# A change to a kernel

A Trainium2 kernel in raw Bass for eight cores. Each change is traced through the code before it is run; then its result is given, and at the end why.

## The inputs

From the reference program:

~~~python
D_MODEL = 1024
BATCH = 1
SEQ = 512
DEPTH = 1
D_MIX = D_MODEL
M_HEADS = 4
M_DH = D_MODEL // 8
M_WIDTH = M_HEADS * M_DH
CONV_W = 4
CHUNK = 64
A_HEADS = 8
A_DH = D_MODEL // 16
A_WIDTH = A_HEADS * A_DH
IDX_HEADS = 8
IDX_DH = 64
TOPK_MAX = 256
Q_BLOCK = 128
P_HEADS = 8
N_KEYS = 128
N_EXPERTS = N_KEYS * N_KEYS
P_DK = 128
P_TOPK = 16
P_TOK_BLOCK = 128
EPS = 1e-6
_COL_SIZES = (M_WIDTH, M_WIDTH, M_WIDTH, M_WIDTH, M_HEADS, M_HEADS,
              A_WIDTH, A_DH, A_DH, IDX_HEADS * IDX_DH, IDX_DH, IDX_HEADS)
D_IN = 4 * M_WIDTH + 2 * M_HEADS + A_WIDTH + 2 * A_DH + IDX_HEADS * IDX_DH + IDX_DH + IDX_HEADS
F_GATE_OFFSET = 4 * M_WIDTH + M_HEADS
kernel_name = "hymba_mlstm_dsa_peer_block"
_drawn_inputs = setup_inputs
def setup_inputs(seed: int = 0) -> dict:
    key = jax.random.key(seed)
    ks = jax.random.split(key, 20)
    f32 = jnp.float32
    D = D_MODEL
    nrm = lambda k, s: jax.random.normal(k, s, f32)
    x = nrm(ks[0], (BATCH, SEQ, D))
    c = nrm(ks[1], (BATCH, D))
    w_ada = nrm(ks[2], (DEPTH, D, 6 * D)) * (0.5 * D ** -0.5)
    b_ada = nrm(ks[3], (DEPTH, 6 * D)) * 0.02
    norm1_g = 1.0 + 0.02 * nrm(ks[4], (DEPTH, D))
    w_in = nrm(ks[5], (DEPTH, D, D_IN)) * D ** -0.5
    f_bias = jnp.linspace(3.0, 6.0, M_HEADS, dtype=f32)
    b_in = (0.02 * nrm(ks[6], (DEPTH, D_IN))).at[:, F_GATE_OFFSET:F_GATE_OFFSET + M_HEADS].add(f_bias)
    conv_qk = nrm(ks[7], (DEPTH, CONV_W, 2 * M_WIDTH)) * CONV_W ** -0.5
    out_norm_m = 1.0 + 0.02 * nrm(ks[8], (DEPTH, M_WIDTH))
    out_norm_a = 1.0 + 0.02 * nrm(ks[9], (DEPTH, A_WIDTH))
    w_out = nrm(ks[10], (DEPTH, D_MIX, D)) * D_MIX ** -0.5
    norm2_g = 1.0 + 0.02 * nrm(ks[11], (DEPTH, D))
    w_peer_q = nrm(ks[12], (DEPTH, D, P_HEADS * P_DK)) * D ** -0.5
    peer_sub_keys = nrm(ks[13], (DEPTH, P_HEADS, 2, N_KEYS, P_DK // 2)) * (P_DK // 2) ** -0.5
    peer_u = nrm(ks[14], (DEPTH, N_EXPERTS, D)) * D ** -0.5
    peer_v = nrm(ks[15], (DEPTH, N_EXPERTS, D)) * P_HEADS ** -0.5
    final_g = 1.0 + 0.02 * nrm(ks[16], (D,))
    return {"x": x, "c": c, "w_ada": w_ada, "b_ada": b_ada, "norm1_g": norm1_g,
            "w_in": w_in, "b_in": b_in, "conv_qk": conv_qk, "out_norm_m": out_norm_m,
            "out_norm_a": out_norm_a, "w_out": w_out, "norm2_g": norm2_g,
            "w_peer_q": w_peer_q, "peer_sub_keys": peer_sub_keys, "peer_u": peer_u,
            "peer_v": peer_v, "final_g": final_g}
def setup_inputs(seed=0):
    import zlib
    import numpy as np
    out = dict(_drawn_inputs(seed))
    spreads = {}
    factors = {'norm1_g': 4.634,
     'out_norm_m': 79.053,
     'out_norm_a': 49.317,
     'norm2_g': 25.204,
     'final_g': 26.175}
    for name, (base, spread) in spreads.items():
        noise = np.random.default_rng([zlib.crc32(name.encode()), seed]).standard_normal(out[name].shape)
        drawn = base * np.exp(spread * noise) if base else spread * noise
        out[name] = __import__('jax').numpy.asarray(drawn.astype(out[name].dtype))
    for name, factor in factors.items():
        out[name] = (out[name] * factor).astype(out[name].dtype)
    return out
~~~

## The kernel

This version passes the check below. Parts that the changes do not touch are left out, as marked.

~~~python
import concourse.bass as bass
from concourse import mybir
from contextlib import ExitStack
CORES = 8
D = 1024
T = 512
P = 128
KB = D // P
NT = T // P
OWN = T // CORES
OWN0 = T - OWN
CONV_W = 4
WIN0 = OWN0 - 4
WIN = T - WIN0
M_HEADS, M_DH = 4, 128
A_HEADS, A_DH = 8, 64
PAIRS = A_HEADS // 2
# ... lines 18 to 28 left out
C_QA, C_IA, C_MK, C_MISC, C_MQ, C_MO = 64, 72, 73, 77, 78, 82
C_CONVQ, C_CONVK = 86, 102
# ... lines 31 to 37 stand in the diff
    slot = (7, 8, 4, 5, 0, 1, 2, 3)[n - ADA_G1]
    return slot, slot if slot >= 7 else slot + ADA_SLOTS
def ada_round(n):
    before = ada_slot(n)[1]
    return 1 if before is None else ada_round(before) + 1
# ... lines 43 to 49 left out
class Steps:
    def __init__(self, eng, sem):
        self.eng, self.sem, self.n = eng, sem, 0
    def did(self, ins):
        ins.then_inc(self.sem, 1)
        self.n += 1
    def settle(self, back=0):
        if self.n - back > 0:
            self.eng.wait_ge(self.sem, self.n - back)
# ... lines 59 to 61 left out
def build_layer(nc, x_in, cols_in, rows_in, ada_in, w_a, w_qo, w_v, g2_in, wout_in, wq_in, keys_in, experts, out):
    fp32, fp32r, u32 = mybir.dt.float32, mybir.dt.float32r, mybir.dt.uint32
    ALU, ACT, AX = mybir.AluOpType, mybir.ActivationFunctionType, mybir.AxisListType
    BASE = 16512
    def at(name, shape, offset, dt=fp32):
        size = 4
        for n in shape[1:]:
            size *= n
        assert BASE + offset + size <= 229344, (name, offset, size)
        return nc.alloc_sbuf_tensor_at(name, shape, dt, offset=BASE + offset)
    x = at("x", [P, KB, T], 0)
    wa_raw = at("wa_raw", [P, WA_SLOTS, WA], 16384)
    wa_hi = at("wa_hi", [P, 2, SPLIT_A], 37888, fp32r)
    wa_lo = at("wa_lo", [P, 2, SPLIT_A], 44032, fp32r)
# ... lines 76 to 82 stand in the diff
    prob = at("prob", [P, PAIRS, T], 18432)
    ada_side = at("ada_side", [P, SIDE_SLOTS, D], 26624)
    ring = at("ring", [P, BASE_RING, 2 * D], 0)
    A1 = 66560
    hs_hi = at("hs_hi", [P, KB, T], A1, fp32r)
    hs_lo = at("hs_lo", [P, KB, T], A1 + 16384, fp32r)
    x_sq = at("x_sq", [P, KB, T], A1 + 16384)
    wq = at("wq", [P, PAIRS, KB, 256], A1)
    ring_more = at("ring_more", [P, RING - BASE_RING, 2 * D], A1)
    ada_wide = at("ada_wide", [P, WIDE_SLOTS, D], A1 + 8192)
    A2 = A1 + 32768
    scaled = at("scaled", [P, 2, T], A2)
    row_src = at("row_src", [1, R_G2], A2 + 4096)
    ada_early = at("ada_early", [P, ADA_SLOTS - ADA_RING, D], A2 + 12288)
    wout = at("wout", [P, KB, D], A2)
    wg2 = at("wg2", [P, KB, D], A2)
    A3 = A2 + 32768
# ... lines 100 to 110 stand in the diff
    g2_bc = at("g2_bc", [P, D // 2], A3 + 4096)
    fg_bc = at("fg_bc", [P, D // 2], A3 + 8192)
    dot_junk = at("dot_junk", [P, 2, D], A3 + 12288)
    y_end = at("y_end", [P, D // 2], A3 + 20480)
    A4 = A3 + 26624
    qa = at("qa", [P, A_HEADS, OWN], A4)
    ia = at("ia", [P, T], A4 + 2048)
    misc = at("misc", [P, NT, P], A4 + 4096)
    zk = at("zk", [P, M_HEADS, T], A4 + 6144)
    v_aug = at("v_aug", [P, NT, M_HEADS, M_DH + 1], A4 + 14336)
# ... lines 121 to 131 stand in the diff
    h_own = at("h_own", [P, KB, WIN], A4 + 38048)
    x2 = at("x2", [P, KB, OWN], A4 + 40224)
    wv_hi = at("wv_hi", [P, WV_SLOTS, T], A4 + 40224, fp32r)
# ... lines 135 to 154 left out
    def packer(start, end):
        free = [start]
        def small(name, shape, dt=fp32):
            n = 4
            for k in shape[1:]:
                n *= k
            n = (n + 31) // 32 * 32
            free[0] += n
            assert free[0] <= end, name
            return at(name, shape, free[0] - n, dt)
        return small
    small = packer(A4 + 50464, 229344 - BASE)
    cols = small("cols", [P, C_END])
    ident = small("ident", [P, P])
# ... lines 169 to 179 left out
    g1 = small("g1", [P, KB])
    amp2 = small("amp2", [P, KB])
    sh2 = small("sh2", [P, KB])
    idx_w = small("idx_w", [P, PAIRS])
    best8 = small("best8", [P, 8])
    s_max = small("s_max", [P, PAIRS])
# ... lines 186 to 194 stand in the diff
    best_u = late("best_u", [P, 2, P_TOPK], u32)
    best_f = late("best_f", [P, 2, P_TOPK])
    top = late("top", [P, PAIRS, P_TOPK])
# ... lines 198 to 214 left out
    bank = [nc.alloc_psum_tensor(f"bank{i}", [P, 512], fp32) for i in range(8)]
# ... lines 216 to 220 left out
    gate_bank, value_bank, num_bank = bank[1], bank[6], bank[2:4]
    att_bank, hm_bank, proj_bank, sum_bank = bank[0], bank[1], [bank[2], bank[7]], bank[5]
# ... lines 223 to 226 left out
    ROW_W, ROW_L, ROW_MX, ROW_B = range(4)
    W_SCALE = float(M_DH) ** -0.5
    ctx = ExitStack()
    with ctx:
        names = {}
        def S(name):
            if name not in names:
                names[name] = ctx.enter_context(nc.semaphore(name))
            return names[name]
        block = ctx.enter_context(nc.Block())
        def ring_full(eng, n):
            eng.wait_ge(S(f"ring_in{n % RING}"), 16 * (n // RING + 1))
        def ring_slot(n):
            slot = n % RING
            return ring[:, slot, :] if slot < BASE_RING else ring_more[:, slot - BASE_RING, :]
# ... lines 242 to 267 stand in the diff
        blocks = [4 * half + j for j in range(4) for half in range(2)]
        def ada_full(eng, n):
            eng.wait_ge(S(f"ada_in{ada_slot(n)[0]}"), 16 * ada_round(n))
        @block.sync
        def _(sp):
            for k in range(4):
                sp.dma_start(x[:, 2 * k:2 * k + 2, :], x_in[:, 2 * k:2 * k + 2, :]).then_inc(S(f"xq_in{k}"), 16)
            def ada_load(n):
                slot, before = ada_slot(n)
                if before is not None:
# ... lines 278 to 288 stand in the diff
                sp.dma_start(wa_raw[:, kb % WA_SLOTS, :], w_a[kb]).then_inc(S(f"wa_in{kb % WA_SLOTS}"), 16)
            def wqo_load(kb):
                if kb >= WQO_SLOTS:
                    sp.wait_ge(S("qo_done"), kb - WQO_SLOTS + 1)
                sp.dma_start(wqo_raw[:, kb % WQO_SLOTS, :], w_qo[kb]).then_inc(S(f"wqo_in{kb % WQO_SLOTS}"), 16)
            def wv_load(kb):
                if kb >= WV_RAW:
                    sp.wait_ge(S("wv_low"), kb - WV_RAW + 1)
                sp.dma_start(wv_raw[:, kb % WV_RAW, :], w_v[kb]).then_inc(S(f"wv_in{kb % WV_RAW}"), 16)
            def wout_load(k):
                if k == 0:
                    sp.wait_ge(S("h_low"), KB)
                    sp.wait_ge(S("h_own"), KB)
                    sp.wait_ge(S("ada_used"), ADA_G1 + 4)
                sp.dma_start(wout[:, 2 * k:2 * k + 2, :], wout_in[:, 2 * k:2 * k + 2, :]).then_inc(S("wout_in"), 16)
# ... lines 304 to 348 left out
            ada_load(22)
# ... lines 350 to 374 stand in the diff
            sp.wait_ge(S("proj_done"), 1)
            wg2_load(0)
            wg2_load(1)
            sp.wait_ge(S("proj_done"), 3)
            wg2_load(2)
            wg2_load(3)
            sp.dma_start(row_end[:, :], rows_in[:, R_G2:R_END]).then_inc(S("end_in"), 16)
            sp.wait_ge(S("out_ready"), 1)
            sp.dma_start(out, y_end[:, :]).then_inc(S("out_saved"), 16)
            sp.wait_ge(S("out_saved"), 16)
        @block.gpsimd
        def _(pool):
# ... lines 387 to 443 left out
            for n in range(WHOLE):
                pair, k = divmod(n, P_TOPK)
                if k == 0:
                    pool.wait_ge(S("first"), pair + 1)
# ... lines 448 to 470 left out
        def _(act):
# ... lines 472 to 475 left out
            for k in (2, 3):
                act.wait_ge(S(f"xq_in{k // 2}"), 16)
                A(x_sq[:, k, :], x[:, k, :], ACT.Square).then_inc(S("x_sq"), 1)
# ... lines 479 to 481 left out
            for n in range(2):
                A(silu_bc[:, n * 512:(n + 1) * 512], bank[5 + n][:, :], ACT.Silu).then_inc(S("c_bc"), 1)
            A(warm[:, :], ones[:, 0:1], ACT.Sqrt)
            act.wait_ge(S("xq_in3"), 16)
            A(x_sq[:, 6, :], x[:, 6, :], ACT.Square).then_inc(S("x_sq"), 1)
            act.wait_ge(S("mean"), 1)
            A(rstd[:, :], rstd[:, :], ACT.Sqrt).then_inc(S("root"), 1)
            def wa_high(kb):
                act.wait_ge(S(f"wa_in{kb % WA_SLOTS}"), 16 * (kb // WA_SLOTS + 1))
                if kb >= 2:
                    act.wait_ge(S("a_done"), kb - 1)
# ... lines 493 to 499 stand in the diff
                    act.wait_ge(S("v_used"), kb - WV_SLOTS + 1)
                A(wv_hi[:, kb % WV_SLOTS, :], wv_raw[:, kb % WV_RAW, :], ACT.Copy).then_inc(S("wv_high"), 1)
            for kb in range(KB):
                act.wait_ge(S("h_scaled"), kb + 1)
                A(hs_hi[:, kb, :], scaled[:, kb % 2, :], ACT.Identity, bias=sh1[:, kb:kb + 1]).then_inc(S("h_high"), 1)
# ... lines 505 to 510 stand in the diff
                    act.wait_ge(S("idx_added"), p - 1)
                A(relu[:, p % 2, :], idx_bank[p % 2][:, :], ACT.Relu).then_inc(S("idx_relu"), 1)
            def conv_taps(c):
                act.wait_ge(S("zk_masked"), 1)
                if c >= 2:
                    act.wait_ge(S("conv_k"), c - 1)
                    act.wait_ge(S("k_ready"), c - 1)
# ... lines 518 to 521 left out
            def conv_silu(c):
                act.wait_ge(S("conv_k"), c + 1)
                A(zk[:, c, :], taps[:, c % 2, 0, :], ACT.Silu).then_inc(S("k_ready"), 1)
            act.wait_ge(S("qa_done"), 1)
            A(qa_tok[:, :], bank[0][:, :], ACT.Copy).then_inc(S("tok_out"), 1)
            value_high(0)
            act.wait_ge(S("qa_done"), 2)
            A(ia[:, :], bank[1][:, :], ACT.Identity, bias=cols[:, C_IA:C_IA + 1]).then_inc(S("a_out"), 1)
            act.wait_ge(S("qa_done"), 3)
            A(zmisc[:, :], bank[6][:, :], ACT.Identity, bias=cols[:, C_MISC:C_MISC + 1]).then_inc(S("a_out"), 1)
# ... lines 532 to 535 left out
            A(misc[:, :, :], bank[6][:, :].rearrange("p (j e) -> p j e", j=NT), ACT.Copy).then_inc(S("misc"), 1)
# ... lines 537 to 542 left out
            act.wait_ge(S("a_done"), KB)
# ... lines 544 to 550 stand in the diff
            own.do(A(rows[:, ROW_MX, :], rows[:, ROW_L, :], ACT.Abs))
            own.do(A(rows[:, ROW_MX, :], rows[:, ROW_MX, :], ACT.Exp, scale=-1.0))
            A(rows[:, ROW_MX, :], rows[:, ROW_MX, :], ACT.Ln, bias=1.0).then_inc(S("soft_f"), 1)
# ... lines 554 to 564 left out
            act.wait_ge(S("qo_done"), KB)
# ... lines 566 to 572 stand in the diff
                ins.then_inc(S("mo_ready"), 1)
            conv_silu(3)
            act.wait_ge(S("conv_q"), 1)
# ... lines 576 to 582 stand in the diff
                A(v_aug[:, j, :, 0:M_DH], mv_bank[j][:, :].rearrange("p (h d) -> p h d", h=M_HEADS), ACT.Copy
                  ).then_inc(S("mv_out"), 1)
            def att_exp(p):
                act.wait_ge(S("s_masked"), p + 1)
                A(prob[:, p, :], prob[:, p, :], ACT.Exp, bias=s_neg[:, p:p + 1], scale=A_DH ** -0.5,
                  accum_out=s_sum[:, p:p + 1]).then_inc(S("p_ready"), 1)
# ... lines 589 to 600 left out
            act.wait_ge(S("root"), 1)
# ... lines 602 to 620 stand in the diff
            act.wait_ge(S("sq_sum"), 2)
            A(rstd2[:, :], sum_bank[:, 0:OWN], ACT.Sqrt, scale=1.0 / D, bias=eps[:, :]).then_inc(S("root"), 1)
# ... lines 623 to 648 left out
            A(silu_rep[:, :, :], silu_c[:, :].unsqueeze(2).broadcast_to([P, KB, OWN]), ACT.Copy).then_inc(S("c_rep"), 1)
# ... lines 650 to 655 left out
            for n in range(SLOTS):
# ... lines 657 to 670 left out
                A(diag[:, n % 2, :], half_sum[:, 0:OWN], ACT.Copy, scale=coef[:, n:n + 1]).then_inc(S("diag"), 1)
            own.do(A(warm[:, :], ones[:, 0:1], ACT.Sqrt))
            for k, c in enumerate(quarters):
                act.wait_ge(S("y_end"), k + 1)
                A(dot_junk[:, 0, c], y_end[:, c], ACT.Square, accum_out=y_ms[:, k:k + 1]).then_inc(S("y_sq"), 1)
            act.wait_ge(S("sq_sum"), 3)
            A(y_rs[:, :], sum_bank[:, 0:1], ACT.Sqrt, scale=1.0 / D, bias=eps[:, :]).then_inc(S("root"), 1)
        @block.vector
        def _(dve):
# ... lines 680 to 683 left out
            def inverse_root(n, ms, rs):
                V.tensor_scalar(rs, ms, 1.0 / D, EPS, ALU.mult, ALU.add).then_inc(S("mean"), 1)
                dve.wait_ge(S("root"), n + 1)
                own.do(V.reciprocal(rs, rs))
            def ada_sum(n):
                if n < ADA_DVE:
                    ada_full(dve, n)
# ... lines 691 to 697 stand in the diff
            def shift_and_scale(kb):
                n = 2 * kb
                if kb > 1:
                    ada_sum(n)
                if kb > 0:
                    ada_sum(n + 1)
                dve.wait_ge(S("ada_used"), n + 2)
# ... lines 705 to 717 left out
            V.tensor_tensor(x_sq[:, 2, :], x_sq[:, 0, :], x_sq[:, 2, :], ALU.add).then_inc(S("x_sq_dve"), 1)
            dve.wait_ge(S("xq_in2"), 16)
# ... lines 720 to 723 left out
            V.tensor_tensor(x_sq[:, 6, :], x_sq[:, 6, :], x_sq[:, 7, :], ALU.add).then_inc(S("x_sq_dve"), 1)
# ... lines 725 to 736 left out
            for kb in range(KB):
# ... lines 738 to 740 left out
                V.scalar_tensor_tensor(out=scaled[:, kb % 2, :], in0=x[:, kb, :], scalar=amp1[:, kb:kb + 1],
                                       in1=bank[7][:, :], op0=ALU.mult, op1=ALU.mult).then_inc(S("h_scaled"), 1)
# ... lines 743 to 753 left out
                if kb == 0:
# ... lines 755 to 761 stand in the diff
            ada_sum(16)
            ada_sum(17)
            dve.wait_ge(S("tok_tr"), 1)
            V.tensor_tensor(qa[:, :, :], bank[0][:, :].rearrange("p (h t) -> p h t", h=A_HEADS),
                            cols[:, C_QA:C_QA + A_HEADS].unsqueeze(2).broadcast_to([P, A_HEADS, OWN]), ALU.add
# ... lines 767 to 773 left out
            for p in range(PAIRS):
# ... lines 775 to 778 left out
                else:
                    dve.wait_ge(S("idx_added"), p)
                    ins = V.scalar_tensor_tensor(out=score[:, :], in0=relu[:, p % 2, :], scalar=w, in1=score[:, :],
                                                 op0=ALU.mult, op1=ALU.add)
                ins.then_inc(S("idx_added"), 1)
# ... lines 784 to 827 left out
            dve.wait_ge(S("qo_done"), KB)
            own.do(V.tensor_tensor(zq[:, :, :], mq_bank[:, 0:M_HEADS * WIN].rearrange("p (c t) -> p c t", c=M_HEADS),
                                   cols[:, C_MQ:C_MQ + M_HEADS].unsqueeze(2).broadcast_to([P, M_HEADS, WIN]), ALU.add))
# ... lines 831 to 843 stand in the diff
            def masked(p):
                dve.wait_ge(S("logits"), p + 1)
                own.do(V.tensor_tensor_reduce(out=prob[:, p, :], in0=logit_bank[p % 2][:, :], in1=score[:, :], scale=1.0,
                                              scalar=-3.0e38, op0=ALU.add, op1=ALU.max, accum_out=s_max[:, p:p + 1]))
                V.tensor_scalar(s_neg[:, p:p + 1], s_max[:, p:p + 1], -A_DH ** -0.5, None, ALU.mult
                                ).then_inc(S("s_masked"), 1)
# ... lines 850 to 856 stand in the diff
                V.scalar_tensor_tensor(out=sdec[:, 2 * b:2 * b + 2, :, :].rearrange("p j h t -> p (j h t)"),
# ... lines 858 to 901 stand in the diff
            own.do(V.tensor_tensor(att_sq[:, :, :], att[:, :, :], att[:, :, :], ALU.mult))
            own.do(V.reduce_sum(o_rs[:, :], att_sq[:, :, :], AX.X))
            V.scalar_tensor_tensor(out=o_rs[:, :], in0=o_rs[:, :], scalar=1.0 / A_DH, in1=s_sum[:, :], op0=ALU.mult,
                                   op1=ALU.add).then_inc(S("heads_mean"), 1)
            dve.wait_ge(S("heads_root"), 2)
# ... lines 907 to 916 stand in the diff
            own.did(V.tensor_tensor(sh2[:, :], ada_acc[:, ADA_DVE:], cols[:, C_SH2:C_SH2 + KB], ALU.add))
# ... lines 918 to 920 left out
            own.did(V.tensor_tensor(column(amp2[:, :]), turned, column(cols[:, C_SC2:C_SC2 + KB]), ALU.add))
            own.settle()
# ... lines 923 to 938 stand in the diff
                V.tensor_tensor(four(x2_amp[:, :, :]), four(x2[:, :, :]), amp.unsqueeze(3).broadcast_to([P, 2, 2, OWN]),
# ... lines 940 to 942 left out
            def peer_input(b):
# ... lines 944 to 946 left out
                V.tensor_tensor(h2d[:, k, :, :], x2_normed[:, k, :].unsqueeze(2).broadcast_to(doubled),
                                sh2[:, k].unsqueeze(2).unsqueeze(3).broadcast_to(doubled), ALU.add).then_inc(S("h2_ready"), 1)
# ... lines 949 to 956 left out
            def experts(p, n, new):
                dve.wait_ge(S("first"), p + 1)
# ... lines 959 to 961 left out
                wide = [P, n, n]
# ... lines 963 to 996 left out
            def route(p):
                dve.wait_ge(S("s_out"), p + 1)
                s = lambda a: s12[:, p, a, :]
                for k in range(2):
# ... lines 1001 to 1008 left out
                    if k == 0:
# ... lines 1010 to 1013 left out
                        V.tensor_copy(expert[:, p, 0:1], expert_f[:, 0:1]).then_inc(S("first"), 1)
# ... lines 1015 to 1027 left out
            def expert_dots(p, first, end):
                for n in range(p * P_TOPK + first, p * P_TOPK + end):
# ... lines 1030 to 1032 left out
                    V.tensor_tensor_reduce(out=dot_junk[:, n % 2, :], in0=ring_slot(n)[:, 0:D], in1=h2_tok[:, :],
                                           scale=1.0, scalar=0.0, op0=ALU.mult, op1=ALU.add,
                                           accum_out=dots[:, n:n + 1]).then_inc(S("dot"), 1)
# ... lines 1036 to 1046 left out
            for k, c in enumerate(quarters):
                dve.wait_ge(S("y_done"), k + 1)
                own.do(V.tensor_tensor(y_end[:, c], y_bank[k][:, 0:D // 4], g2_bc[:, c], ALU.mult))
                V.tensor_tensor(y_end[:, c], y_end[:, c], x2_tok[:, c], ALU.add).then_inc(S("y_end"), 1)
# ... lines 1051 to 1055 left out
        def _(pe):
            mm, tr = nc.tensor.matmul, nc.tensor.transpose
# ... lines 1058 to 1063 left out
            def row(b, r):
                mm(bank[b][:, :], ones[0:1, :], row_src[0:1, r:r + 512], start=True, stop=True).then_inc(S("row_bc"), 1)
# ... lines 1066 to 1083 left out
            for j in range(NT):
                ins = mm(bank[7][:, j * P:(j + 1) * P], rstd[:, j:j + 1].broadcast_to([P, P]), ident[:, :], start=True,
                         stop=True)
            ins.then_inc(S("rstd_bc"), 1)
# ... lines 1088 to 1094 stand in the diff
                hi, lo = (lambda c: wa_hi[:, kb % 2, c - IA:c - IA + P]), (lambda c: wa_lo[:, kb % 2, c - IA:c - IA + P])
                pe.wait_ge(S(f"wa_in{kb % WA_SLOTS}"), 16 * (kb // WA_SLOTS + 1))
                pe.wait_ge(S("h_own"), kb + 1)
                for half in range(2):
                    ins = mm(bank[0][below(half), :], h_own[:, kb, WIN - OWN:],
                             wa_raw[:, kb % WA_SLOTS, QA + half * T:QA + (half + 1) * T], start=first, stop=last,
                             skip_group_check=True)
# ... lines 1102 to 1120 left out
            def own_gates(kb):
# ... lines 1122 to 1125 left out
                ins.then_inc(S("qo_done"), 1)
# ... lines 1127 to 1168 left out
            pe.wait_ge(S("idx_added"), PAIRS)
            mm(bank[0][:, :], half_sum[:, :], score[:, :], start=True, stop=True).then_inc(S("idx_sum"), 1)
# ... lines 1171 to 1175 left out
            def gate_columns():
                pe.wait_ge(S("rows_ready"), 1)
# ... lines 1178 to 1184 stand in the diff
                ins.then_inc(S("col_tr"), 1)
# ... lines 1186 to 1206 left out
            def keys_with_queries():
                pe.wait_ge(S("k_ready"), M_HEADS)
# ... lines 1209 to 1220 left out
            def project(first, end, k):
                for kb in range(first, end):
                    for half in range(2):
                        w = wout[:, kb, half * D // 2:(half + 1) * D // 2]
                        ins = mm(proj_bank[k][below(half), 0:D // 4], cat[:, kb, :], w[:, quarters[k]], start=(kb == 0),
# ... lines 1226 to 1239 stand in the diff
            value_product(1)
# ... lines 1241 to 1255 left out
            logits(0)
# ... lines 1257 to 1264 stand in the diff
            pe.wait_ge(S("mv_out"), NT)
# ... lines 1266 to 1284 stand in the diff
            ada_product(4, 8)
# ... lines 1286 to 1292 left out
            project(0, 4, 1).then_inc(S("proj_done"), 1)
# ... lines 1294 to 1298 left out
            for k in range(2):
                project(4, KB, k).then_inc(S("proj_done"), 1)
            for k in range(2):
                pe.wait_ge(S("proj_out"), k + 1)
# ... lines 1303 to 1305 left out
            def square_sums(first, end):
                for kb in range(first, end):
                    pe.wait_ge(S("x2_sq"), kb + 1)
                    ins = mm(sum_bank[:, 0:OWN], ones[:, :], x2_sq[:, kb, :], start=(kb == 0), stop=(kb == KB - 1),
                             skip_group_check=True)
# ... lines 1311 to 1398 left out
def lay_out(inputs):
# ... lines 1400 to 1412 left out
    first = lambda m: np.concatenate([by_head(m), m[:, ik], m[:, ak], m[:, mk], misc(m)], axis=1)
# ... lines 1414 to 1446 left out
    for core in range(CORES):
# ... lines 1448 to 1466 left out
~~~

## The check

Each version is built for the chip and then run in the instruction-level simulator with its race detector on. The run must end, and the outputs must be finite and agree with the reference within bounds. A version can fail by a data race, a semaphore race, a deadlock, NaN or inf, wrong values, a read of memory that it has not written, or a refusal by the build. The simulator fills memory that was never written with NaN and refuses most reads of bytes that still belong to an earlier tile.

## Change 1, to the kernel above

~~~diff
--- before.py
+++ after.py
@@ -31,7 +31,7 @@
 C_OUTM, C_OUTA, C_POS, C_END = 118, 122, 126, 127
 R_C, R_VALID, R_MV, R_G2, R_FG, R_END = 0, 1024, 1536, 2048, 3072, 4096
 ADA_RING, ADA_SLOTS, ADA_G1, ADA_DVE, ADA_ALL = 4, 9, 2 * KB, 3 * KB, 5 * KB
-SIDE_SLOTS, WIDE_SLOTS = 4, 6
+SIDE_SLOTS, WIDE_SLOTS = 5, 6
 def ada_slot(n):
     if n < ADA_G1:
         return n % ADA_SLOTS, n - ADA_SLOTS if n >= ADA_SLOTS else None
@@ -76,7 +76,6 @@
     ada_raw = at("ada_raw", [P, ADA_RING, D], 50176)
     rows = at("rows", [4, 4, T], 0)
     taps = at("taps", [P, 2, CONV_W, T], 10240)
-    x_own = at("x_own", [P, KB, OWN], 8192)
     zmisc = at("zmisc", [P, T], 8192)
     decay = at("decay", [P, NT, M_HEADS, OWN], 10240)
     sdec = at("sdec", [P, NT, M_HEADS, OWN], 14336)
@@ -100,11 +99,12 @@
     wqo_raw = at("wqo_raw", [P, WQO_SLOTS, WQO], A3)
     wv_raw = at("wv_raw", [P, WV_RAW, T], A3 + 12288)
     wv_lo = at("wv_lo", [P, WV_SLOTS, T], A3 + 20480, fp32r)
+    ada_late = at("ada_late", [P, D], A3 + 8192)
     qtap = at("qtap", [P, CONV_W, M_HEADS, OWN], A3)
     prob_t = at("prob_t", [P, 2, NT, P], A3 + 4096)
-    num = at("num", [OWN, M_HEADS, M_DH + 1], A3 + 12288)
-    hm = at("hm", [OWN, M_HEADS, M_DH], A3 + 14368)
-    hm_sq = at("hm_sq", [OWN, M_HEADS, M_DH], A3 + 16416)
+    num = at("num", [P, 2, M_DH + 1], A3 + 12288)
+    hm = at("hm", [P, 2, M_DH], A3 + 14368)
+    hm_sq = at("hm_sq", [P, 2, M_DH], A3 + 16416)
     proj = at("proj", [P, D // 2], A3 + 16416)
     cat = at("cat", [P, KB, OWN], A3 + 18464)
     x2_tok = at("x2_tok", [P, D // 2], A3)
@@ -121,11 +121,12 @@
     zq = at("zq", [P, M_HEADS, WIN], A4 + 22592)
     qc = at("qc", [P, M_HEADS, OWN], A4 + 23680)
     mo = at("mo", [P, M_HEADS, OWN], A4 + 24704)
+    x_own = [at("x_own_low", [P, 4, OWN], A4 + 37024), at("x_own_high", [P, 4, OWN], A4 + 30880)]
     mo_tok = at("mo_tok", [P, 2 * P], A4 + 24704)
     causal = at("causal", [P, T], A4 + 25728)
     valid1 = at("valid1", [P, 1 + T], A4 + 27776)
     valid, valid_before = valid1[:, 1:], valid1[:, 0:T]
-    mv_bias = at("mv_bias", [P, T], A4 + 29856)
+    mv_half = at("mv_half", [P, 2, M_DH], A4 + 29856)
     score = at("score", [P, T], A4 + 31904)
     qa_tok = at("qa_tok", [P, T], A4 + 31904)
     relu = at("relu", [P, 2, T], A4 + 33952)
@@ -186,9 +187,9 @@
     s_neg = small("s_neg", [P, PAIRS])
     s_sum = small("s_sum", [P, PAIRS])
     o_rs = small("o_rs", [P, PAIRS])
-    emm = small("emm", [OWN, M_HEADS])
-    den = small("den", [OWN, M_HEADS])
-    hrs = small("hrs", [OWN, M_HEADS])
+    emm = small("emm", [P, 2])
+    den = small("den", [P, 2])
+    hrs = small("hrs", [P, 2])
     wcol = small("wcol", [P, NT, M_HEADS])
     late = packer(A4 + 22592, A4 + 25728)
     best = late("best", [P, 2, P_TOPK])
@@ -242,26 +243,21 @@
         def ada_chunk(n):
             slot = ada_slot(n)[0]
             return ada_raw[:, slot, :] if slot < ADA_RING else ada_early[:, slot - ADA_RING, :]
+        FIRST_WIDE, FIRST_RAW = SIDE_SLOTS + 1, SIDE_SLOTS + 1 + WIDE_SLOTS
         def ada_block(m):
-            if m < ADA_RING:
-                return ada_raw[:, m, :]
-            if m < ADA_RING + SIDE_SLOTS:
-                return ada_side[:, m - ADA_RING, :]
-            if m < ADA_RING + SIDE_SLOTS + WIDE_SLOTS:
-                return ada_wide[:, m - ADA_RING - SIDE_SLOTS, :]
-            return ada_side[:, m - ADA_RING - SIDE_SLOTS - WIDE_SLOTS, :]
-        def block_sem(m):
-            if m < ADA_RING + SIDE_SLOTS:
-                return f"ada_in{m}"
-            wide = m - ADA_RING - SIDE_SLOTS
-            return f"ada_in{ADA_SLOTS - 1 + wide // 2}" if wide < WIDE_SLOTS else block_sem(ADA_RING + wide - WIDE_SLOTS)
-        def block_round(m):
-            if m < ADA_RING + SIDE_SLOTS:
-                return ada_round({0: 20, 1: 21, 2: 22, 3: 23, 4: 18, 5: 19, 6: 15, 7: 16}[m]) + 1
-            wide = m - ADA_RING - SIDE_SLOTS
-            if wide >= WIDE_SLOTS:
-                return block_round(ADA_RING + wide - WIDE_SLOTS) + 1
-            return ada_round(17) + 1 if wide < 2 else 1
+            if m < SIDE_SLOTS:
+                return ada_side[:, m, :]
+            if m < FIRST_WIDE:
+                return ada_late[:, :]
+            return ada_wide[:, m - FIRST_WIDE, :] if m < FIRST_RAW else ada_raw[:, m - FIRST_RAW, :]
+        block_in = {0: ("ada_in4", 4), 1: ("ada_in5", 4), 2: ("ada_in6", 3), 3: ("ada_in7", 3), 4: ("ada_in8", 3),
+                    5: ("wa_in0", 4), 6: ("wa_in1", 4), 8: ("wa_in2", 3), 10: ("wqo_in2", 3),
+                    12: ("ada_in0", 4), 13: ("ada_in1", 4), 14: ("ada_in2", 4), 15: ("ada_in3", 4)}
+        def block_load_sem(m):
+            return S(block_in[m][0])
+        def block_full(eng, m):
+            sem, loads = block_in[m - m % 2 if FIRST_WIDE <= m < FIRST_RAW else m]
+            eng.wait_ge(S(sem), 16 * loads)
         quarters = [slice(0, D // 4), slice(D // 4, D // 2)]
         below = lambda k: slice(k * OWN, (k + 1) * OWN)
         mo_turned = lambda c: mo_bank[:, (2 + c % 2) * P + c // 2 * OWN:(2 + c % 2) * P + (c // 2 + 1) * OWN]
@@ -278,11 +274,11 @@
                     sp.wait_ge(S("ada_used"), before + 1)
                 sp.dma_start(ada_chunk(n), ada_in[n]).then_inc(S(f"ada_in{slot}"), 16)
             def block_load(m):
-                sp.dma_start(ada_block(m), ada_in[ADA_DVE + m]).then_inc(S(block_sem(m)), 16)
+                sp.dma_start(ada_block(m), ada_in[ADA_DVE + m]).then_inc(block_load_sem(m), 16)
             def block_pair(m):
-                wide = m - ADA_RING - SIDE_SLOTS
+                wide = m - FIRST_WIDE
                 sp.dma_start(ada_wide[:, wide:wide + 2, :], ada_in[ADA_DVE + m:ADA_DVE + m + 2].rearrange("n p d -> p n d")
-                             ).then_inc(S(block_sem(m)), 16)
+                             ).then_inc(block_load_sem(m), 16)
             def wa_load(kb):
                 if kb >= WA_SLOTS:
                     sp.wait_ge(S("a_done"), kb - WA_SLOTS + 1)
@@ -350,25 +346,22 @@
             ada_load(23)
             wout_load(2)
             wout_load(3)
-            for m in range(4, 8):
+            for m in range(FIRST_WIDE):
                 block_load(m)
             sp.wait_ge(S("v_done"), NT)
+            block_pair(6)
             block_pair(8)
             block_pair(10)
-            block_pair(12)
             sp.dma_start(wq[:, 0, :, :], wq_in[0]).then_inc(S("xq_in0"), 16)
-            for m in range(4):
-                sp.wait_ge(S("ada_used"), ADA_G1 + 5 + m)
-                block_load(m)
-            for m in (14, 15):
-                sp.wait_ge(S("ada_mm"), m - 13)
-                block_load(m)
             for side in range(2):
                 sp.dma_start(keys[64 * side:64 * side + 64, :, :], keys_in[side]).then_inc(S("keys_in"), 16)
-            sp.wait_ge(S("k_ready"), M_HEADS)
-            sp.dma_start(x_own[:, :, :], x_in[:, :, OWN0:]).then_inc(S("x_own_in"), 16)
-            for p in range(1, PAIRS):
-                sp.wait_ge(S("ada_used"), ADA_DVE + 2 * p)
+            for m in range(FIRST_RAW, 2 * KB):
+                sp.wait_ge(S("ada_used"), ADA_G1 + 5 + m - FIRST_RAW)
+                block_load(m)
+            sp.wait_ge(S("ada_mm"), KB)
+            sp.dma_start(wq[:, 1, :, :], wq_in[1]).then_inc(S("xq_in1"), 16)
+            for p in range(2, PAIRS):
+                sp.wait_ge(S("ada_used"), ADA_DVE + 2 * (p - 1))
                 sp.dma_start(wq[:, p, :, :], wq_in[p]).then_inc(S(f"xq_in{p}"), 16)
             def wg2_load(k):
                 sp.dma_start(wg2[:, 2 * k:2 * k + 2, :], g2_in[:, 2 * k:2 * k + 2, :]).then_inc(S("end_in"), 16)
@@ -493,7 +486,10 @@
                 A(wa_hi[:, kb % 2, :], wa_raw[:, kb % WA_SLOTS, IA:], ACT.Copy).then_inc(S("wa_high"), 1)
             act.wait_ge(S("row_bc"), 4)
             A(valid[:, :], bank[3][:, :], ACT.Copy).then_inc(S("row_out"), 1)
-            A(mv_bias[:, :], bank[4][:, :], ACT.Copy).then_inc(S("row_out"), 1)
+            for half in range(2):
+                A(mv_half[below(half), :, :],
+                  bank[4][below(half), :].rearrange("p (b a d) -> p b a d", a=2, d=M_DH)[:, :, half, :], ACT.Copy
+                  ).then_inc(S("row_out"), 1)
             def value_high(kb):
                 act.wait_ge(S(f"wv_in{kb % WV_RAW}"), 16 * (kb // WV_RAW + 1))
                 if kb >= WV_SLOTS:
@@ -505,6 +501,9 @@
                 A(h_own[:, kb, :], scaled[:, kb % 2, WIN0:], ACT.Identity, bias=sh1[:, kb:kb + 1]
                   ).then_inc(S("h_own"), 1)
                 wa_high(kb)
+                if kb == 2:
+                    act.wait_ge(S("xq_in2"), 16)
+                    A(x_own[1][:, :, :], x[:, 4:8, OWN0:], ACT.Copy).then_inc(S("x_own"), 1)
             def idx_relu(p):
                 act.wait_ge(S("idx_dot"), p + 1)
                 if p >= 2:
@@ -544,7 +543,10 @@
             for c in range(1, M_HEADS):
                 keys_out(c)
             value_high(2)
+            act.wait_ge(S("idx_added"), PAIRS)
+            A(x_own[0][:, :, :], x[:, 0:4, OWN0:], ACT.Copy).then_inc(S("x_own"), 1)
             conv_taps(0)
+            act.wait_ge(S("x_own"), 2)
             own.did(A(rows[:, ROW_W, :], zmisc[MI:MI + 4, :], ACT.Copy))
             own.did(A(rows[:, ROW_L, :], zmisc[MF:MF + 4, :], ACT.Copy))
             own.settle()
@@ -566,7 +568,8 @@
             A(mo_tok[:, :], mo_bank[:, 0:2 * P], ACT.Copy).then_inc(S("tok_out"), 1)
             act.wait_ge(S("col_tr"), 1)
             A(wcol[:, :, :], gate_bank[:, 0:16].rearrange("p (j h) -> p j h", j=NT), ACT.Copy).then_inc(S("wcol"), 1)
-            A(emm[:, :], gate_bank[0:OWN, 16:20], ACT.Copy).then_inc(S("wcol"), 1)
+            for half in range(2):
+                A(emm[below(half), :], gate_bank[below(half), 16 + half:20:2], ACT.Copy).then_inc(S("wcol"), 1)
             act.wait_ge(S("tok_tr"), 2)
             for c in range(M_HEADS):
                 ins = A(mo[:, c, :], mo_turned(c), ACT.Sigmoid, bias=cols[:, C_MO + c:C_MO + c + 1])
@@ -576,7 +579,7 @@
             A(qc[:, :, :], qtap[:, 0, :, :], ACT.Silu).then_inc(S("q_ready"), 1)
             act.wait_ge(S("decay_arg"), 1)
             A(decay[:, :, :, :], decay[:, :, :, :], ACT.Exp).then_inc(S("decay_exp"), 1)
-            act.wait_ge(S("wcol"), 2)
+            act.wait_ge(S("wcol"), 3)
             A(emm[:, :], emm[:, :], ACT.Exp, scale=-1.0).then_inc(S("emm"), 1)
             for j in range(NT):
                 act.wait_ge(S("v_done"), j + 1)
@@ -602,19 +605,21 @@
             A(warm[:, :], ones[:, 0:1], ACT.Sqrt)
             for b in range(2):
                 act.wait_ge(S("num_dot"), b + 1)
-                A(num[:, 2 * b:2 * b + 2, :], num_bank[b][0:OWN, 0:2 * (M_DH + 1)].rearrange("p (h e) -> p h e", h=2),
-                  ACT.Copy).then_inc(S("num_out"), 1)
-            for h in range(M_HEADS):
-                act.wait_ge(S("num_bias"), h + 1)
-                A(hm_sq[:, h, :], num[:, h, 0:M_DH], ACT.Square, accum_out=hrs[:, h:h + 1]).then_inc(S("num_sq"), 1)
+                A(num[:, b, :], num_bank[b][:, 0:M_DH + 1], ACT.Copy).then_inc(S("num_out"), 1)
+            for b in range(2):
+                act.wait_ge(S("num_bias"), b + 1)
+                A(hm_sq[:, b, :], num[:, b, 0:M_DH], ACT.Square, accum_out=hrs[:, b:b + 1]).then_inc(S("num_sq"), 1)
             act.wait_ge(S("heads_mean"), 1)
             A(hrs[:, :], hrs[:, :], ACT.Sqrt).then_inc(S("heads_root"), 1)
             prob_out(2)
             prob_out(3)
+            act.wait_ge(S("heads_mean"), 2)
+            A(o_rs[:, :], o_rs[:, :], ACT.Sqrt).then_inc(S("heads_root"), 1)
             act.wait_ge(S("ada_mm"), KB)
             A(ada_row[:, :], ada_bank[:, 0:2 * P], ACT.Copy).then_inc(S("ada_row"), 1)
-            act.wait_ge(S("heads_mean"), 2)
-            A(o_rs[:, :], o_rs[:, :], ACT.Sqrt).then_inc(S("heads_root"), 1)
+            for k, c in enumerate(quarters):
+                act.wait_ge(S("proj_done"), k + 2)
+                A(proj[:, c], proj_bank[k][:, 0:D // 4], ACT.Copy).then_inc(S("proj_out"), 1)
             for k in range(KB):
                 act.wait_ge(S("x2_ready"), k + 1)
                 A(x2_sq[:, k, :], x2[:, blocks[k], :], ACT.Square).then_inc(S("x2_sq"), 1)
@@ -691,7 +696,7 @@
                     chunk = ada_chunk(n)
                 else:
                     m = n - ADA_DVE + KB
-                    dve.wait_ge(S(block_sem(m)), 16 * block_round(m))
+                    block_full(dve, m)
                     chunk = ada_block(m)
                 V.tensor_tensor_reduce(out=chunk, in0=chunk, in1=silu_bc[:, :], scale=1.0, scalar=0.0, op0=ALU.mult,
                                        op1=ALU.add, accum_out=ada_acc[:, n:n + 1]).then_inc(S("ada_used"), 1)
@@ -755,7 +760,7 @@
                     shift_and_scale(1)
                 own.settle()
                 if kb == 4:
-                    dve.wait_ge(S("row_out"), 2)
+                    dve.wait_ge(S("row_out"), 3)
                     own.do(V.tensor_scalar(causal[:, :], valid[:, :], -1.0, -NEG, ALU.add, ALU.mult))
                     own.do(V.tensor_scalar(causal[:, OWN0:], iota[:, :], cols[:, C_POS:C_POS + 1], NEG, ALU.is_gt,
                                            ALU.mult))
@@ -831,13 +836,14 @@
             before = zq[:, :, 0:WIN - OWN]
             V.tensor_tensor(before, before, valid[:, WIN0:OWN0].unsqueeze(1).broadcast_to([P, M_HEADS, WIN - OWN]), ALU.mult
                             ).then_inc(S("zq_ready"), 1)
-            dve.wait_ge(S("wcol"), 2)
+            dve.wait_ge(S("wcol"), 3)
             dve.wait_ge(S("k_ready"), M_HEADS - 1)
             four = [P, NT, M_HEADS, OWN]
             own.do(V.tensor_tensor(decay[:, :, :, :], wcol[:, :, :].unsqueeze(3).broadcast_to(four),
                                    gate_bank[:, 256:].rearrange("p (h t) -> p h t", h=M_HEADS).unsqueeze(1).broadcast_to(four),
                                    ALU.subtract))
             V.tensor_scalar(decay[:, :, :, :], decay[:, :, :, :], 0.0, None, ALU.min).then_inc(S("decay_arg"), 1)
+            ada_sum(20)
             best_keys(1)
             own.do(V.tensor_scalar(score[:, :], score[:, :], (NEG + TAKEN) / 2, NEG, ALU.is_gt, ALU.mult))
             own.do(V.tensor_tensor(score[:, :], score[:, :], causal[:, :], ALU.add))
@@ -850,7 +856,6 @@
             dve.wait_ge(S("k_ready"), M_HEADS)
             masked(0)
             masked(1)
-            masked(2)
             dve.wait_ge(S("decay_cut"), 1)
             for b in range(2):
                 dve.wait_ge(S("qk_dot"), b + 1)
@@ -858,44 +863,42 @@
                                        in0=dot_bank[b][:, :], scalar=W_SCALE,
                                        in1=decay[:, 2 * b:2 * b + 2, :, :].rearrange("p j h t -> p (j h t)"),
                                        op0=ALU.mult, op1=ALU.mult).then_inc(S("decayed"), 1)
-            ada_sum(20)
+            masked(2)
             ada_sum(21)
             masked(3)
             ada_sum(22)
-            ada_sum(23)
             dve.wait_ge(S("mo_ready"), M_HEADS)
             four_tiles = [P, 4, OWN]
             own.do(V.tensor_tensor(mo[:, :, :], mo[:, :, :], cols[:, C_OUTM:C_OUTM + 4].unsqueeze(2).broadcast_to(four_tiles),
                                    ALU.mult))
-            for h in range(M_HEADS):
-                dve.wait_ge(S("num_out"), h // 2 + 1)
-                V.scalar_tensor_tensor(out=num[:, h, 0:M_DH], in0=mv_bias[0:OWN, h * M_DH:(h + 1) * M_DH],
-                                       scalar=num[:, h, M_DH:], in1=num[:, h, 0:M_DH], op0=ALU.mult, op1=ALU.add
-                                       ).then_inc(S("num_bias"), 1)
+            for b in range(2):
+                dve.wait_ge(S("num_out"), b + 1)
+                V.scalar_tensor_tensor(out=num[:, b, 0:M_DH], in0=mv_half[:, b, :], scalar=num[:, b, M_DH:],
+                                       in1=num[:, b, 0:M_DH], op0=ALU.mult, op1=ALU.add).then_inc(S("num_bias"), 1)
             own.do(V.scalar_tensor_tensor(out=den[:, :], in0=num[:, :, M_DH], scalar=-1.0, in1=num[:, :, M_DH],
                                           op0=ALU.mult, op1=ALU.max))
             dve.wait_ge(S("emm"), 1)
             own.do(V.tensor_tensor(den[:, :], den[:, :], emm[:, :], ALU.max))
             own.do(V.scalar_tensor_tensor(out=den[:, :], in0=den[:, :], scalar=EPS, in1=den[:, :], op0=ALU.mult,
                                           op1=ALU.mult))
-            dve.wait_ge(S("num_sq"), M_HEADS)
+            dve.wait_ge(S("num_sq"), 2)
             V.scalar_tensor_tensor(out=hrs[:, :], in0=hrs[:, :], scalar=1.0 / M_DH, in1=den[:, :], op0=ALU.mult,
                                    op1=ALU.add).then_inc(S("heads_mean"), 1)
             dve.wait_ge(S("p_ready"), PAIRS)
             three = [P, PAIRS, A_DH]
             own.did(V.scalar_tensor_tensor(out=s_sum[:, :], in0=s_sum[:, :], scalar=EPS, in1=s_sum[:, :], op0=ALU.mult,
                                            op1=ALU.mult))
-            heads = [OWN, M_HEADS, M_DH]
+            heads = [P, 2, M_DH]
             dve.wait_ge(S("heads_root"), 1)
             own.do(V.reciprocal(hrs[:, :], hrs[:, :]))
             V.tensor_tensor(hm[:, :, :], num[:, :, 0:M_DH], hrs[:, :].unsqueeze(2).broadcast_to(heads), ALU.mult
                             ).then_inc(S("hm_ready"), 1)
-            ada_sum(24)
+            ada_sum(23)
             doubled = [P, 4, 2, OWN]
             by_tile = lambda b: b[:, 0:256].rearrange("p (a t) -> p a t", a=4)
             dve.wait_ge(S("hm_tr"), 1)
             V.tensor_tensor(cat[:, 0:4, :], by_tile(hm_bank), mo[:, :, :], ALU.mult).then_inc(S("cat"), 1)
-            ada_sum(25)
+            ada_sum(24)
             dve.wait_ge(S("o_dot"), PAIRS)
             heads_o = value_bank[:, 0:PAIRS * A_DH].rearrange("p (a d) -> p a d", a=PAIRS)
             own.do(V.tensor_copy(att[:, :, :], heads_o))
@@ -907,10 +910,12 @@
             own.do(V.reciprocal(o_rs[:, :], o_rs[:, :]))
             V.tensor_tensor(att[:, :, :], att[:, :, :], o_rs[:, :].unsqueeze(2).broadcast_to(three), ALU.mult
                             ).then_inc(S("att_ready"), 1)
+            for n in range(25, 28):
+                ada_sum(n)
             dve.wait_ge(S("att_tr"), 1)
             V.tensor_tensor(cat[:, 4:8, :], by_tile(att_bank),
                             cols[:, C_OUTA:C_OUTA + 4].unsqueeze(2).broadcast_to(four_tiles), ALU.mult).then_inc(S("cat"), 1)
-            for n in range(26, 32):
+            for n in range(28, 32):
                 ada_sum(n)
             dve.wait_ge(S("ada_used"), ADA_DVE + KB)
             own.did(V.tensor_tensor(g1[:, :], ada_acc[:, ADA_G1:ADA_DVE], cols[:, C_G1:C_G1 + KB], ALU.add))
@@ -923,16 +928,13 @@
             own.did(V.tensor_copy(x2_amp[:, :, OWN], sh2[:, :]))
             own.do(V.scalar_tensor_tensor(out=amp2[:, :], in0=amp2[:, :], scalar=1.0, in1=cols[:, C_N2:C_N2 + KB],
                                           op0=ALU.add, op1=ALU.mult))
-            dve.wait_ge(S("x_own_in"), 16)
-            for k, c in enumerate(quarters):
-                dve.wait_ge(S("proj_done"), k + 2)
-                V.tensor_copy(proj[:, c], proj_bank[k][:, 0:D // 4]).then_inc(S("proj_out"), 1)
+            dve.wait_ge(S("x_own"), 2)
             for b in range(2):
                 dve.wait_ge(S("proj_tr"), b + 1)
                 for n in blocks[4 * b:4 * b + 4]:
                     c = n % 2 * P + n // 4 * OWN
                     V.scalar_tensor_tensor(out=x2[:, n, :], in0=turn_bank[b][:, c:c + OWN], scalar=g1[:, n:n + 1],
-                                           in1=x_own[:, n, :], op0=ALU.mult, op1=ALU.add).then_inc(S("x2_ready"), 1)
+                                           in1=x_own[n // 4][:, n % 4, :], op0=ALU.mult, op1=ALU.add).then_inc(S("x2_ready"), 1)
                 dve.wait_ge(S("x2_ready"), 4 * b + 4)
                 four = lambda t: t.rearrange("p (a k) t -> p a k t", a=2)[:, :, 2 * b:2 * b + 2, 0:OWN]
                 amp = amp2[:, :].rearrange("p (a k) -> p a k", a=2)[:, :, 2 * b:2 * b + 2]
@@ -1088,7 +1090,7 @@
             for k in range(2):
                 mm(bank[2][:, 0:256], ident[:, :], x[:, 0, 0:256], start=True, stop=True)
             pe.wait_ge(S("c_bc"), 2)
-            pe.wait_ge(S("row_out"), 2)
+            pe.wait_ge(S("row_out"), 3)
             for kb in range(KB):
                 first, last = kb == 0, kb == KB - 1
                 raw = lambda c: wa_raw[:, kb % WA_SLOTS, c:c + P]
@@ -1178,7 +1180,8 @@
                 pe.wait_ge(S("idx_relu"), PAIRS)
                 for j in range(NT):
                     tr(gate_bank[:, 4 * j:4 * j + 4], rows[:, ROW_W, j * P:(j + 1) * P], ident[0:4, 0:4])
-                tr(gate_bank[0:OWN, 16:20], rows[:, ROW_B, OWN0:], ident[0:4, 0:4])
+                for half in range(2):
+                    mm(gate_bank[below(half), 16:20], rows[:, ROW_B, OWN0:], ident[0:4, 0:4], start=True, stop=True)
                 for h in range(M_HEADS):
                     ins = mm(gate_bank[:, 256 + h * OWN:256 + (h + 1) * OWN], ident[0:4, h:h + 1].broadcast_to([4, P]),
                              rows[:, ROW_MX, OWN0:], start=True, stop=True)
@@ -1226,14 +1229,13 @@
                                  stop=(kb == KB - 1), skip_group_check=True)
                 return ins
             def ada_product(first, end):
-                for k in range(first, end):
-                    m = (k + ADA_RING) % KB
-                    if k == 0:
+                for m in range(first, end):
+                    if m == 0:
                         pe.wait_ge(S("mv_out"), 3)
-                    pe.wait_ge(S(block_sem(m)), 16 * block_round(m))
+                    block_full(pe, m)
                     for g in range(4):
                         ins = mm(ada_bank[32 * g:32 * g + 32, 0:256], silu_c[:, m:m + 1].broadcast_to([P, 32]),
-                                 ada_block(m)[:, g * 256:(g + 1) * 256], start=(k == 0), stop=(k == KB - 1),
+                                 ada_block(m)[:, g * 256:(g + 1) * 256], start=(m == 0), stop=(m == KB - 1),
                                  skip_group_check=True)
                     ins.then_inc(S("ada_mm"), 1)
             value_product(0)
@@ -1257,8 +1259,8 @@
             value_product(7)
             logits(1)
             keys_with_queries()
+            ada_product(0, 4)
             logits(2)
-            ada_product(0, 4)
             prob_tr(0)
             prob_tr(1)
             logits(3)
@@ -1266,19 +1268,19 @@
             pe.wait_ge(S("decayed"), 2)
             pe.wait_ge(S("pool_filled"), 1)
             for b in range(2):
-                for h in (2 * b, 2 * b + 1):
-                    c = (h % 2) * (M_DH + 1)
-                    for j in range(NT):
-                        ins = mm(num_bank[b][0:OWN, c:c + M_DH + 1], sdec[:, j, h, :], v_aug[:, j, h, :], start=(j == 0),
-                                 stop=(j == NT - 1))
+                for j in range(NT):
+                    for half in range(2):
+                        h = 2 * b + half
+                        ins = mm(num_bank[b][below(half), 0:M_DH + 1], sdec[:, j, h, :], v_aug[:, j, h, :], start=(j == 0),
+                                 stop=(j == NT - 1), skip_group_check=True)
                 ins.then_inc(S("num_dot"), 1)
             values(0)
             prob_tr(2)
             values(1)
             prob_tr(3)
             pe.wait_ge(S("hm_ready"), 1)
-            for h in range(M_HEADS):
-                ins = tr(hm_bank[:, h * OWN:(h + 1) * OWN], hm[:, h, :], ident[0:OWN, 0:OWN])
+            for b in range(2):
+                ins = tr(hm_bank[:, b * P:(b + 1) * P], hm[:, b, :], ident[:, :])
             ins.then_inc(S("hm_tr"), 1)
             values(2)
             values(3)
~~~

### Trace

1. Hunks in order.
- SIDE_SLOTS 4 → 5. x_own moves from byte 8192 to two tiles in A4.
- ada_late is new at A3+8192. num, hm, hm_sq, emm, den, hrs go from 64 partitions × 4 heads to 128 × 2.
- mv_bias becomes mv_half.
- ada_block and its semaphore table are rewritten.
- Sync loads are reordered, with keys and wq moved.
- ACT: two mv_half copies (row_out 3), x_own copies, two emm copies (wcol 3), num copies, and the proj copies taken from DVE.
- DVE: ada_sum moves, masked(2) later, head work per b.
- PE: row_out 3, gate matmuls, ada_product order, num matmuls on both halves, two hm transposes.

2. Bytes of x_own. Low: A4+37024 + 4·64·4 = A4+38048, where h_own starts. It lies on the last 1024 bytes of relu (A4+33952 to 38048). High: A4+30880 to 31904. mv_half is A4+29856 to 30880, and score starts at 31904. All fit.

3. Does the low copy overwrite live relu data? ACT does `act.wait_ge(S("idx_added"), PAIRS)` first. idx_added 4 is the DVE's last read of relu[:, 1]. Closed. Its source x[:, 0:4] is bytes 0 to 8191. A printed tile over it is rows, which ACT writes after `act.wait_ge(S("x_own"), 2)`.

4. Does the high copy read x in time? At kb == 2 ACT waits xq_in2 and has already waited xq_in3, so k = 4..7 have landed. zmisc (8192) and taps (10240) overwrite those bytes later. Both come from ACT, a strict FIFO. The zmisc write follows qa_done 3, behind PE's h_own waits, which include later ACT increments (kb 3 to 7). By then the earlier copy has completed. DVE reads under x_own 2, and `x_own[n // 4][:, n % 4, :]` maps n = 0 → low 0, 3 → low 3, 7 → high 3.

5. Head packing. `rearrange("p (b a d)")[:, :, half, :]` picks head 2b+half on partitions below(half). The num matmul has h = 2b+half into num_bank[b][below(half), 0:129]. emm takes columns 16+half and 18+half, which are heads half and 2+half. All agree. Transposed hm puts column b·128 + half·64 + t = (2b+half)·64 + t, the order by_tile expects.

6. Do the interleaved accumulation groups in one bank clear each other? Half 0 writes partitions 0–63, half 1 writes 64–127. The Trainium skill's PSUM page gives the zero region as bank × written quadrants, so groups in different quadrants are independent. j = 0 starts each half and j = 3 ends each.

7. Gate matmul: lhsT rows[4, 64], rhs ident[4, 4], output [64, 4] at partition 0 or 64. It is a transpose by product. Its start flag clears bits, not data, and nothing accumulates there. ROW_B is covered by rows_ready. Legal.

8. Counts. row_out is 1 + 2 = 3, with DVE and PE waiting 3. wcol is 1 + 2 = 3, with DVE and ACT waiting 3, so the DVE read of gate_bank does not meet ACT's copies. num_bias and num_sq are 2 with waits to 2. num_out stays at 2.

9. Load counts. Slots 4 and 5 carry three ada loads (n = 4, 13, 18; 5, 14, 19), so the block is the 4th. Slot 6 has 6, 15 → 3rd. Slots 7 and 8 → 3rd. Slots 0–3 → 4th. The tile bounds give three wa slots: wa_in0 has kb 0, 3, 6 → 4; wa_in1 has 1, 4, 7 → 4; wa_in2 has 2, 5 → 3. Three wqo slots: kb 2, 5 → 3. The table matches each. Blocks on ada_in4 to 8 follow wout_load(0)'s ada_used 20, past sums 15–19, so no older wait on them can be met by the new load.

10. Raw blocks. m = 12 waits ada_used 21, so sum 20 has left slot 0. m = 15 waits 24, so sum 23 has left slot 3. Sums 28–31 read m = 12–15 later.

11. wq over ada_wide. wq[1] is A1+8192 to 16384, wide slots 0 and 1 = m 6, 7, read by PE. `sp.wait_ge(S("ada_mm"), KB)` covers it. wq[2] is m 8, 9 and waits ada_used 26 (sums 24, 25). wq[3] is m 10, 11 and waits 28. Exact.

12. ada_side slot 4 is bytes 43008 to 47104, over wa_hi's tail and wa_lo. Slots 2 and 3 already covered part of wa_hi, read by the same a products, at this same Sync place. What orders it would be in lines left out.

13. ada_late is wqo_raw slot 2, last read with kb = 5. The printed wqo_load(7) waits qo_done 5, one short of kb = 5. wout_load(0) waits ada_used 20, and further Sync waits and the place of ada_sum(18), ada_sum(19) and own_gates are left out. The lines shown neither close nor open a race. A later fg_bc over these bytes comes after the ada products.

14. keys now loads after v_done NT without the former ada_used 24 and ada_mm 2 waits. Its offset is left out, so an overlap cannot be shown.

15. Deadlock over masked(2)? PE issues logits(1), keys_with_queries, ada_product(0, 4), logits(2). DVE needs logits 2, then qk_dot 1 and 2, then logits 3. The orders agree. ada_product(0) waits mv_out 3. ACT reaches it through decay_arg, which DVE gives before any masked step. Blocks 0–3 are issued without a late wait.

16. Deadlock at the tail? ACT gives heads_root 2 before ada_mm and proj. DVE needs it for att, then ada_sum(25..27), whose wide blocks are loaded after v_done, then cat 2. PE then gives proj_done 2 and 3, and ACT copies proj. DVE waits proj_tr afterwards. No cycle. The Sync wait on ada_mm KB depends on blocks 0–7, all issued earlier.

17. The proj copy overlaps hm_sq (A3+16416). ACT wrote hm_sq and then waited heads_mean 1, which DVE gives after num_sq 2. Ordered. Reading PSUM from ACT into fp32 SBUF is legal, and PE waits proj_out.

18. Each traced count and layout agrees. The riskiest access is the ada_late load into wqo slot 2. It is followed by the slot-4 side load and the earlier keys load. No failure follows from the printed lines, so a pass is forecast, with a data race as the main alternative.

Verdict before the run: it passes the check (chance of passing: 73 in 100).

### Result

The version failed with a data race.

~~~text
RaceCondition: Single-core race (core 0)
WRITE(ada_late_76) without proper synchronization with prior op READ(wqo_raw_73) which is PE instruction #263, but this WRITE is only synchronized with PE instructions through #262. The current op is SDMA packets on HWDGE queue of SP (qSPDynamicHW) engines 0,1,2,3,4,5,6,7,8,9,10,11,12,13,14,15 (#61 on engine 0).
Prior Instruction I-2623 :  PE Matmult wait:S[wqo_in2]>=32 out=[dt.float32@bank7_set:[[512, 128], [1, 68]]] in=[dt.float32@h_own_106_set+340:[[544, 128], [1, 68]], dt.float32@wqo_raw_73_set+2048:[[3072, 128], [1, 128]]] start_tensor_calc=False stop_tensor_calc=False tile_size=(128, 128) tile_position=(0, 0) 
Current Instruction I-272 :  SP DMACopy out=[dt.float32@ada_late_76_set:[[1024, 128], [1, 1024]]] in=[dt.float32@in_ada_set+3801088:[[1024, 128], [1, 1024]]] queue=qSPDynamicHW mode=Copy oob_is_err=True cce_op=AluOpType.bypass single_packet=False ant_dge_precooked=True  update:S[wa_in0]+=16
~~~

## Trying a fix

Step 13 named this pair but left it undecided. The message's write is `block_load(5)` into `ada_late`, at A3+8192, and its update of `wa_in0` agrees. The read starts at element 2048 of `wqo_raw` rows of 3072, which is slot 2. Its wait for 32 on `wqo_in2` marks the second load there, kb = 5, so PE #263 belongs to `own_queries(5)`. `wqo_load(7)` waits only `qo_done` 5, which ends kb = 4, likely #262. The change added `ada_late` without a guard. The repair must supply `qo_done` 6. The wait belongs directly before block 5, so that the side blocks keep their order. Blocks 10 and 11, issued after `v_done`, lie in other bytes.

~~~diff
--- before.py
+++ after.py
@@ -347,6 +347,8 @@
             wout_load(2)
             wout_load(3)
-            for m in range(FIRST_WIDE):
+            for m in range(SIDE_SLOTS):
                 block_load(m)
+            sp.wait_ge(S("qo_done"), 6)
+            block_load(SIDE_SLOTS)
             sp.wait_ge(S("v_done"), NT)
             block_pair(6)
~~~

`qo_done` 6 completes every PE read of kb = 5, and kb = 2 precedes it, so slot 2 is free. No new deadlock is expected: all `wqo` loads precede the wait, and PE needs block 5 only much later. The space and the load counts stay. The main risk is a second race hidden by the first, most likely the earlier `keys` load, whose bytes are left out, or the low `x_own` copy. Chance of passing: 77 in 100.

The patched version failed with a data race.

~~~text
RaceCondition: Single-core race (core 0)
READ(x_own_low_97) without proper synchronization with prior op WRITE(row_end_124) that updates end_in to 80, but this READ only waited on end_in >= 0. The prior op is SDMA packets on HWDGE queue of SP (qSPDynamicHW) engines 0 (#79 on engine 0).
Prior Instruction I-301 :  SP DMACopy out=[dt.float32@row_end_124_set:[[2048, 1], [1, 2048]]] in=[dt.float32@in_rows_set+2048:[[2048, 1], [1, 2048]]] queue=qSPDynamicHW mode=Copy oob_is_err=True cce_op=AluOpType.bypass single_packet=False ant_dge_precooked=True  update:S[end_in]+=16
[cut]
~~~

### A second try, on top of the first

The first repair holds: the `ada_late` race is gone and one it hid now shows. The prior write is Sync's load of `row_end`, which raises `end_in` to 80 as fifth load after four `wg2_load` calls. The current read of `x_own_low` waited on no `end_in`; its instruction is cut. The only printed reader is the DVE's residual sum, which ends in `x2_ready`. Change 1 put `x_own` into A4, and the message shows `row_end` on the low half; its offset is left out. Sync waits only `proj_done` 3, while the reads come later, after `proj_tr`. The load must wait for all eight reads, `x2_ready` KB. Blocks 4 to 7 read `x_own_high`, so this count covers it too, should `row_end`'s 8192 bytes reach it.

~~~diff
--- before.py
+++ after.py
@@ -374,4 +374,5 @@
             wg2_load(2)
             wg2_load(3)
+            sp.wait_ge(S("x2_ready"), KB)
             sp.dma_start(row_end[:, :], rows_in[:, R_G2:R_END]).then_inc(S("end_in"), 16)
             sp.wait_ge(S("out_ready"), 1)
~~~

All eight residual sums finish before `row_end` is written, so the values they read stay intact. The four `wg2` loads keep their place and `end_in` still ends at 80. A deadlock would need a `row_end` reader ahead of `proj_tr` on PE, which is unlikely, since the load already follows `proj_done` 3. A third hidden race, such as the one on `keys`, remains the larger risk. Chance of passing: 77 in 100.

The patched version passed the check.

The passing run bears out both waits together. The first wait was also run alone: the `ada_late` report was gone and the `row_end` race stopped that run. The second wait was not run without the first, and nothing was run on a chip. The patch cures both faults and keeps every part of the change. Block 5 and the Sync loads behind it now wait for `qo_done` 6, and `row_end` waits for all eight residual sums. That "all `wqo` loads precede the wait" rests on left-out lines. No other printed place needs mending.

## Why change 1 failed

A load into a new DMA target must be ordered, by a wait of its own, an explicit drain or a chain of other waits, after the compute instruction that last read its bytes. `ada_used` counts DVE sums, and the first message shows that it ordered nothing further on PE here. The second rule is the same for a later load: `row_end` may land on `x_own_low` only after its last reader, and `proj_done` comes before the residual sums.

The deciding rule is in the messages; the code's semaphores supply the counts. On a chip (not run) the first load could replace weights under the matmul: the Trainium skill's overview page calls unsynchronised concurrent access to the same memory a real hazard. Before change 1 no ada block lay in A3, and `x_own` lay at byte 8192, outside A4.

The trace in hindsight. Step 13 stood at the first fault and let it go. It wrote that "wqo_load(7) waits qo_done 5, one short of kb = 5", and then that "The lines shown neither close nor open a race". No printed line closed it, so it had to count as open. It was assumed that the `ada_used` 20 wait or an unseen line would supply the missing count. Yet `ada_used` is incremented by `ada_sum` on DVE. The one printed DVE wait on all eight groups, `dve.wait_ge(S("qo_done"), KB)`, comes well after `ada_sum(17)`, and nothing printed puts it ahead of sums 18 and 19. The new load had no wait of its own either.

Step 18 then drew a pass from "No failure follows from the printed lines", which takes a missing proof of a race for safety, though it did rank this load as the riskiest access. The semaphore counts of step 9, `wqo_in2` included, recount correctly.

Step 2 checked the new bytes of `x_own` against their neighbours and said "All fit". No step asked whether a later load lands on them before DVE has read `x_own` for the last `x2_ready`. The second message showed that `row_end` does. Its offset is left out, so the printed lines could not show the overlap, but they do show that the load waited for no residual sum. The patched version orders it.

To carry over. When a change lays a new DMA target over a slot of an old ring, compute which index last used that slot and demand a consumer count that covers it, waited for directly or reached through other waits. The ring's own reuse waits stop short of its last rounds, so a count one too low is an open race until a named line closes it. When a change moves a tile, ask also which later load writes the new bytes, and whether it waits for the tile's last reader.
